# A change to a kernel

A Trainium2 kernel in raw Bass. Each change is traced through the code before it is run; then its result is given, and at the end why.

## The inputs

From the reference program:

~~~python
D_MODEL = 2048
BATCH = 1
SEQ = 256
DEPTH = 1
CHUNK = 64
HEAD_DIM = 128
N_MIX_HEADS = D_MODEL // HEAD_DIM
SB_HEADS = N_MIX_HEADS // 2
RET_HEADS = N_MIX_HEADS - SB_HEADS
SB_WIDTH = SB_HEADS * HEAD_DIM
RET_WIDTH = RET_HEADS * HEAD_DIM
MIX_WIDTH = SB_WIDTH + RET_WIDTH
IN_WIDTH = 3 * SB_WIDTH + 4 * RET_WIDTH
Q_BLOCK = 128
ROPE_THETA = 10000.0
PEER_HEADS = 8
PEER_KEYS = 128
PEER_EXPERTS = PEER_KEYS * PEER_KEYS
PEER_KEY_DIM = 256
PEER_HALF = PEER_KEY_DIM // 2
PEER_TOPK = 16
PEER_TOKEN_BLOCK = 128
LN_EPS = 1e-5
NORM_EPS = 1e-6
DEEPNORM_ALPHA = (2.0 * DEPTH) ** 0.25
DEEPNORM_BETA = (8.0 * DEPTH) ** -0.25
kernel_name = 'hybrid_sb_retention_peer_block'
_drawn_inputs = setup_inputs
def setup_inputs(seed: int = 0) -> dict:
    key = jax.random.key(seed)
    ks = jax.random.split(key, 14)
    f32 = jnp.float32
    def nrm(k, shape, scale):
        return scale * jax.random.normal(k, shape, f32)
    return {
        'x': jax.random.normal(ks[0], (BATCH, SEQ, D_MODEL), f32),
        'w_in': nrm(ks[1], (DEPTH, D_MODEL, IN_WIDTH), D_MODEL ** -0.5),
        'sb_norm_w': 1.0 + nrm(ks[2], (DEPTH, SB_WIDTH), 0.02),
        'ret_norm_w': 1.0 + nrm(ks[3], (DEPTH, RET_WIDTH), 0.02),
        'w_out': nrm(ks[4], (DEPTH, MIX_WIDTH, D_MODEL), DEEPNORM_BETA * MIX_WIDTH ** -0.5),
        'ln1_w': 1.0 + nrm(ks[5], (DEPTH, D_MODEL), 0.02),
        'ln1_b': nrm(ks[6], (DEPTH, D_MODEL), 0.02),
        'w_pq': nrm(ks[7], (DEPTH, D_MODEL, PEER_HEADS * PEER_KEY_DIM), D_MODEL ** -0.5),
        'sub_keys': nrm(ks[8], (DEPTH, PEER_HEADS, 2, PEER_KEYS, PEER_HALF), PEER_HALF ** -0.5),
        'expert_u': nrm(ks[9], (DEPTH, PEER_EXPERTS, D_MODEL), D_MODEL ** -0.5),
        'expert_v': nrm(ks[10], (DEPTH, PEER_EXPERTS, D_MODEL), DEEPNORM_BETA),
        'ln2_w': 1.0 + nrm(ks[11], (DEPTH, D_MODEL), 0.02),
        'ln2_b': nrm(ks[12], (DEPTH, D_MODEL), 0.02),
    }
def setup_inputs(seed=0):
    import zlib
    import numpy as np
    out = dict(_drawn_inputs(seed))
    spreads = {}
    factors = {'ret_norm_w': 3.145, 'ln2_w': 8.46, 'ln2_b': 8.457, 'sb_norm_w': 2.842}
    for name, (base, spread) in spreads.items():
        noise = np.random.default_rng([zlib.crc32(name.encode()), seed]).standard_normal(out[name].shape)
        drawn = base * np.exp(spread * noise) if base else spread * noise
        out[name] = __import__('jax').numpy.asarray(drawn.astype(out[name].dtype))
    for name, factor in factors.items():
        out[name] = (out[name] * factor).astype(out[name].dtype)
    return out
~~~

## The kernel

This version passes the check below. Parts that the changes do not touch are left out, as marked.

~~~python
from contextlib import ExitStack
import numpy as np
import concourse.bass as bass
from concourse import mybir
P = 128
SEQ, D = 256, 2048
TB = SEQ // P
KT = D // P
HD = 128
SBH, RTH = 8, 8
INW = 3 * SBH * HD + 4 * RTH * HD
CHUNK = 64
PH, PKEYS, TOPK = 8, 128, 16
SETS = 2 * PH
EXPERTS = PKEYS * PKEYS
NT = EXPERTS // P
COLS = 512
# ... lines 18 to 26 left out
Q_V = Q_U + NT * 4
RAWS, SPLITS = 4, 4
PAIRS = NT // 2
# ... lines 30 to 39 left out
FULL, PART = 0, 1
HB = P // 2
DENSE = P + HB
OWN = HB // 2
UT = DENSE + OWN
DOT_SLOTS, DOT_AT = 2, 22
DOTS = OWN * PKEYS // P
HI0, LO0, LOD, HID, WCOLS = 0, DENSE, DENSE + P, 2 * DENSE, 2 * DENSE + HB
STEPS = HB
ROW_SLOTS = 3
UNIT, UNITS, RING, AHEAD = 2 * COLS, 4, 12, 8
# ... lines 51 to 58 left out
HELD_AT = NT - HELD
# ... lines 60 to 72 left out
KEPT = (17, 22, 26, 30, 34, 39, 44)
def layer_kernel(nc, x, w_in, sb_norm_w, ret_norm_w, w_out, ln1_w, ln1_b, w_pq, sub_keys,
                 expert_u, expert_v, ln2_w, ln2_b, tables, small_tables, u_tiles, out):
    f32, f32r, u32 = mybir.dt.float32, mybir.dt.float32r, mybir.dt.uint32
    ACT, ALU, AX = mybir.ActivationFunctionType, mybir.AluOpType, mybir.AxisListType
    ctx = ExitStack()
    with ctx:
        base = 16640
        def at(name, shape, dt, offset):
            return nc.alloc_sbuf_tensor_at(name, [P, *shape], dt, offset=offset)
        A_HI, A_LO = base, base + 16384
        RAW, SPL = base + 32768, base + 49152
        KEEP = base + 65536
        W0 = KEEP + 15872
        act_both = at("act_both", [KT, 2, SEQ], f32r, A_HI)
        act_hi, act_lo = act_both[:, :, 0, :], act_both[:, :, 1, :]
        raw = at("raw", [RAWS, 2, COLS], f32, RAW)
        split_hi = at("split_hi", [SPLITS, COLS], f32r, SPL)
        split_lo = at("split_lo", [SPLITS, COLS], f32r, SPL + 8192)
        small = at("small", [2, P], f32, KEEP)
        places = at("places", [TB, P], u32, KEEP + 1024)
        stats = at("stats", [256], f32, KEEP + 4096)
        moments = at("moments", [TB, RTH, 2], f32, W0 + 127616)
# ... lines 96 to 102 stand in the diff
        halves = at("halves", [4, UT], f32, KEEP + 9216)
        dot_rows = at("dot_rows", [DOTS], u32, KEEP + 8192)
        dots = at("dots", [2, DOTS], f32, KEEP + 12800)
        dot_act = at("dot_act", [HB], f32, KEEP + 13056)
        zeros = at("zeros", [4, SEQ], f32, KEEP + 9216)
        wsplit = at("wsplit", [4, WCOLS], f32r, KEEP + 5120)
        wlast = [at(f"wlast{i}", [WCOLS], f32r, KEEP + (1024, 12800)[i]) for i in range(2)]
        wexp = at("wexp", [NT, DENSE], f32, W0)
        v_hi = at("v_hi", [UNITS, UNIT], f32r, SPL)
        v_tiles = [at(f"v_tile{i}", [UNIT], f32, W0 + 98304 + 4096 * i if i < AHEAD else RAW + 4096 * (i - AHEAD))
                   for i in range(RING)]
        v_lo = [at(f"v_lo{i}", [UNIT], f32r, W0 + 98304 + 4096 * i if i < AHEAD else RAW + 4096 * (i - AHEAD))
                for i in range(RING)]
        proj = at("proj", [TB, INW], f32, W0)
        x_nat = at("x_nat", [TB, D], f32, W0 + 57344)
        mixed = at("mixed", [TB, D], f32, W0 + 73728)
        x1_cols = at("x1_cols", [TB, D], f32, W0 + 73728)
        cst = at("cst", [4608], f32, W0 + 90112)
        norm_w = at("norm_w", [D], f32, W0 + 108544)
        qk_t = at("qk_t", [2, 2, SEQ], f32, W0 + 116736)
        z_sb = at("z_sb", [384], f32, W0 + 120832)
        soft_l = at("soft_l", [384], f32, W0 + 122368)
        soft_p = at("soft_p", [384], f32, W0 + 123904)
# ... lines 126 to 135 left out
        keys_t = at("keys_t", [SETS, PKEYS], f32, W0 + 49152)
        keys_nat = at("keys_nat", [SETS, HD], f32, W0 + 90112)
        scores = at("scores", [TB, SETS, PKEYS], f32, W0 + 98304)
        T0 = W0 + 114688
        idx_f = at("idx_f", [TB * PH, 2, TOPK], f32, T0 + 2048)
        best = at("best", [TB * PH, TOPK], f32, T0 + 4096)
        pos_u = at("pos_u", [TB * PH, TOPK], u32, T0 + 5120)
        pos_i = at("pos_i", [2, TB * PH, TOPK], u32, T0 + 8192)
        cand = at("cand", [TOPK, TOPK], f32, T0 + 10240)
        top_v = at("top_v", [2, TOPK], f32, T0 + 11264)
        rest = at("rest", [256], f32, T0 + 11392)
        gsum = at("gsum", [2, TB * PH], f32, T0 + 14464)
        head_s = at("head_s", [2, 2, PKEYS], f32, W0 + 90112)
        head_i = at("head_i", [2, 2, TOPK], u32, W0 + 92160)
        head_b = at("head_b", [2, TOPK], f32, W0 + 92416)
        head_p = at("head_p", [2, TOPK], u32, W0 + 92544)
        row_sum = at("row_sum", [D], f32, A_HI)
        rows = [at(f"rows{i}", [D], f32, (A_HI + 8192, A_HI + 16384, A_HI + 24576)[i]) for i in range(ROW_SLOTS)]
        row_half = at("row_half", [D], f32, A_HI + 16384)
        low_part = at("low_part", [4, COLS], f32, A_HI + 24576)
        low_moved = at("low_moved", [4, COLS], f32, A_HI + 8192)
        ln2w = at("ln2w", [D], f32, W0)
        ln2b = at("ln2b", [D], f32, W0 + 8192)
# ... lines 159 to 166 stand in the diff
        x1_dram = nc.dram_tensor("x1_dram", (P, TB, D), f32, kind="Internal").ap()
        gate_dram = nc.dram_tensor("gate_dram", (P * NT * DENSE, 1), f32, kind="Internal").ap()
        gate_tiles = gate_dram.rearrange("(p n t) a -> p n (t a)", p=P, n=NT)
        act_dram = nc.dram_tensor("act_dram", (P * NT * OWN, 1), f32, kind="Internal").ap()
        gate_runs = gate_dram.rearrange("(p m) a -> p (m a)", p=P)
        act_tiles = act_dram.rearrange("(p n t) a -> p n (t a)", p=P, n=NT)
        ident, iota = small[:, 0, :], small[:, 1, :]
        cos_t = cst[:, 0:256].rearrange("p (b d) -> p b d", b=TB)
        sin_t = cst[:, 256:512].rearrange("p (b d) -> p b d", b=TB)
        decay = cst[:, 512:3584].rearrange("p (h q) -> p h q", h=RTH)
        tri = cst[:, 3584:3712]
        ones = cst[:, 3712:3840]
        causal = cst[:, 3840:4224]
        masked = cst[:, 4224:4608]
        def sem(name):
            return ctx.enter_context(nc.semaphore(name))
        raw_ready = [sem(f"raw_ready{i}") for i in range(RAWS)]
        hi_ready = sem("hi_ready")
        lo_ready = sem("lo_ready")
        split_free = sem("split_free")
        acc_free = sem("acc_free")
        turned = sem("turned")
        turn_hi = sem("turn_hi")
# ... lines 190 to 224 left out
        picked_in, packed_in = sem("picked_in"), sem("packed_in")
# ... lines 226 to 232 left out
        row_in = [sem(f"row_in{i}") for i in range(ROW_SLOTS)]
        row_used, half_moved, own_summed = sem("row_used"), sem("half_moved"), sem("own_summed")
        low_ready, low_out, low_added, own_rows = (
            sem(n) for n in ("low_ready", "low_out", "low_added", "own_rows"))
        low_in = [sem(f"low_in{q}") for q in range(4)]
        shift_ready, last_scaled = sem("shift_ready"), sem("last_scaled")
        y_last = sem("y_last")
        y_ready = sem("y_ready")
        v_chain, a_chain, g_chain = sem("v_chain"), sem("a_chain"), sem("g_chain")
        MEAN, VAR, RSTD, NHALF, SHIFT, BN, TOKEN, PLACE = 0, 16, 48, 80, 112, 160, 240, 242
        class Chain:
            def __init__(self, eng, s):
                self.eng, self.sem, self.n = eng, s, 0
            def step(self, instruction):
                self.n += 1
                instruction.then_inc(self.sem, 1)
                self.eng.wait_ge(self.sem, self.n)
            def add(self, instruction):
                self.n += 1
                instruction.then_inc(self.sem, 1)
        w_in_v = w_in.rearrange("l (k p) n -> (l p) k n", p=P)
        w_out_v = w_out.rearrange("l (k p) n -> (l p) k n", p=P)
# ... lines 255 to 261 stand in the diff
            return f // 2 % 2, (f // 4 * 2 + f % 2) * 4
        def of_unit(u):
            n = u - 2 * HELD_AT
            j, hf = (u // 2, u % 2) if n < 0 else (HELD_AT + n % HELD, n // HELD)
            return v_v[j * P:(j + 1) * P, hf * UNIT:hf * UNIT + UNIT]
        PQ_RAW = Q_PQ // 8 * DMA1
        U_RAW = PQ_RAW + (Q_U - Q_PQ) // 8 * DMA4
        def raw_free_at(k, pair):
            return pair * 8 + (Q_U + 2 * k + 2)
        block = ctx.enter_context(nc.Block())
        @block.sync
        def _(sp):
            def dense(view, first_q, g, wait, col=None, between=None):
                for kk in range(KT // 2):
                    if between:
                        between(kk)
                    if wait or kk >= RAWS:
                        sp.wait_ge(lo_ready, g * KT + first_q + 2 * kk + 2 - 2 * RAWS)
                    sp.dma_start(raw[:, kk % RAWS, :, :],
                                 view[:, 2 * kk:2 * kk + 2, bass.ds(g * COLS if col is None else col, COLS)]
                                 ).then_inc(raw_ready[kk % RAWS], 16)
            def clear_gates(n):
                sp.dma_start(gate_runs[:, bass.ds(n * (4 * SEQ), 4 * SEQ)], zeros[:, :, :].rearrange("p a t -> p (a t)")
# ... lines 285 to 294 left out
            def by_rows(g, wait, between=None):
                for kk in range(KT // 2):
# ... lines 297 to 300 left out
                    sp.dma_start(raw[:, kk % RAWS, :, :], w_pq_v[:, 2 * kk:2 * kk + 2, bass.ds(g * COLS, COLS)]
                                 ).then_inc(raw_ready[kk % RAWS], 16)
            def u_half(i, k):
                sp.dma_start(raw[:, k, :, :].rearrange("p a b -> p (a b)"), u_tiles[bass.ds(i * (RAWS * P) + k * P, P), :]
# ... lines 305 to 318 left out
            with sp.Fori(1, SB_AT) as g:
                piece = bass.ds(g * PIECE - PIECE, PIECE)
# ... lines 321 to 365 left out
            sp.wait_ge(picked_in, 128)
            sp.wait_ge(topk_done, 2)
            sp.wait_ge(x1_out, X1_OUT)
            for g in range(4):
                sp.dma_start(x1_own[OWN * g:OWN * g + OWN, :], x1_dram[P - OWN:P, PART, :]).then_inc(own_in, 16)
            with sp.Fori(DOT_AT - 1, PREFETCH) as i:
                u_pair(i)
            sp.wait_ge(dot_used, 2 * DOTS)
# ... lines 374 to 393 left out
            sp.dma_start(x1_back[HB:P, PART, :], x1_dram[0:HB, PART, :]).then_inc(x1_in, 16)
            sp.dma_start(x1_back[0:HB, PART, :], x1_dram[HB:P, PART, :]).then_inc(x1_in, 16)
# ... lines 396 to 400 left out
            for b, q, ready, count in ((PART, 2, y_last, 1), (PART, 3, y_last, 2), (PART, 0, y_ready, 1),
                                       (PART, 1, y_last, 3), (FULL, 0, y_ready, 2), (FULL, 1, y_ready, 3),
# ... lines 403 to 405 left out
                if b == PART:
# ... lines 407 to 412 left out
        def _(pe):
# ... lines 414 to 450 left out
            def sb_head(it):
                def after(k):
# ... lines 453 to 471 left out
                    if k == AT_VALUES:
                        pe.wait_ge(a_ready, it + 1)
                        pe.wait_ge(o_out, it)
                        v = bass.ds(it * HD + 2 * SBH * HD, HD)
# ... lines 476 to 666 left out
            def value_tile(j, t, first=False):
                pe.wait_ge(w_lo, j + 1)
                for unit in range(2):
                    hi, lo = v_hi[:, (2 * t + unit) % UNITS, :], v_lo[(2 * t + unit) % RING]
                    pe.wait_ge(v_lo_ready, j * 2 + (unit + 1))
                    for q in (2 * unit, 2 * unit + 1):
                        if first:
                            pe.wait_ge(score_free, NT + q - 1)
                        cols = slice(q % 2 * COLS, q % 2 * COLS + COLS)
                        for b in range(TB):
                            last = value_product(wsplit[:, t % 4, :], q, hi[:, cols], lo[:, cols], b, first, False)
# ... lines 678 to 687 left out
            for half in range(2):
                for t in range(HELD):
                    pe.wait_ge(w_lo, HELD_AT + t + 1) if t < 2 else pe.wait_ge(last_w_lo, t - 1)
                    for q in (2 * half, 2 * half + 1):
                        pe.wait_ge(v_lo_ready, HELD_AT * 2 + half * HELD + t + 1)
                        last = held_product(PART, t, q, t == HELD - 1)
# ... lines 694 to 700 left out
        def _(act):
# ... lines 702 to 735 left out
            def to_proj(stride, first):
                def evacuate(g, parity):
                    act.wait_ge(split_free, g * KT + (KT + SPLITS))
                    nc.scalar.activation(proj[:, :, bass.ds(g * (stride * COLS) + first * COLS, COLS)],
# ... lines 740 to 744 left out
            def sb_head(it):
                def after(q):
# ... lines 747 to 765 left out
                    if q == AT_VALUES + 4:
                        act.wait_ge(o_ready, it + 1)
                        nc.scalar.activation(mixed[:, :, bass.ds(it * HD, HD)],
# ... lines 769 to 840 left out
            def stage_set(h, s):
# ... lines 842 to 844 left out
                nc.scalar.activation(head_s[:, s, :, :], sc3[:, bass.ds(h * 2 + s * SETS, 2), :], ACT.Copy
                                     ).then_inc(set_staged, 1)
            def keep_set(h, s):
                n = h + s * PH
                act.wait_ge(ranked, h * 2 + (s + 1))
                nc.scalar.activation(idx_f[:, bass.ds(n, 1), :, :].rearrange("p a c k -> p (a c) k"), head_i[:, s, :, :],
                                     ACT.Copy)
                nc.scalar.activation(best[:, bass.ds(n, 1), :].rearrange("p a k -> p (a k)"), head_b[:, s, :], ACT.Copy)
                nc.scalar.activation(pos_u[:, bass.ds(n, 1), :].rearrange("p a k -> p (a k)"), head_p[:, s, :],
# ... lines 854 to 893 left out
            def gelu(pair, t, bank):
                act.wait_ge(score_free, pair * 2 + (t + 3))
                row = wexp[:, bass.ds(pair * 2 + t, 1), :].rearrange("p a t -> p (a t)")
# ... lines 897 to 899 left out
            def store_act(pair, t, bank):
# ... lines 901 to 903 left out
                nc.scalar.dma_start(act_tiles[:, bass.ds(n, 1), :].rearrange("p a t -> p (a t)"),
# ... lines 905 to 971 left out
            def split_w(pair):
                slot, j = pair % 2 * 2, 2 * pair
                act.wait_ge(applied, pair + 1)
                if pair == 1:
                    for bank in range(4):
                        act.wait_ge(act_out[bank], 16 + 8 * PAIRS)
                    act.wait_ge(score_free, NT + 2)
# ... lines 979 to 1007 left out
            for i in range(2):
                nc.scalar.activation(wlast[i][:, HID:HID + HB], wexp[:, NT - 2 + i, P:DENSE], ACT.Copy)
                nc.scalar.activation(wlast[i][:, HI0:HI0 + DENSE], wexp[:, NT - 2 + i, 0:DENSE], ACT.Copy
# ... lines 1011 to 1021 left out
            def low_to_sbuf(q):
                act.wait_ge(low_ready, q + 1)
                nc.scalar.activation(low_part[0:HB, q, :], ps[0:HB, 4 * PART + q, :], ACT.Copy, scale=1.0 / ALPHA
                                     ).then_inc(low_out, 1)
            def own_to_psum(q):
                act.wait_ge(low_out, q + 1)
                nc.scalar.activation(ps[0:HB, 4 * PART + q, :], row_sum[0:HB, q * COLS:(q + 1) * COLS], ACT.Copy
# ... lines 1029 to 1040 left out
            scaled(PART, 2)
            scaled(PART, 3)
            scaled(PART, 1)
# ... lines 1044 to 1046 left out
        def _(dve):
# ... lines 1048 to 1071 left out
            def sb_head(it):
                def after(q):
# ... lines 1074 to 1076 left out
                    if q == AT_Z + 7:
# ... lines 1078 to 1083 left out
                        vec.tensor_tensor(soft_p[:, :], soft_p[:, :], causal, ALU.mult).then_inc(spm_ready, 1)
# ... lines 1085 to 1087 left out
                    if q == AT_VALUES + 6:
                        dve.wait_ge(o_out, it + 1)
                        for b in range(TB):
                            vec.bn_stats(bn_sb[:, b, bass.ds(it * 6, 6)], mixed[:, b, bass.ds(it * HD, HD)]
# ... lines 1092 to 1101 left out
            def decayed(it):
# ... lines 1103 to 1105 left out
                vec.tensor_tensor(soft_a[:, p, :], ps[:, 5, 0:384], decay[:, it, :], ALU.mult).then_inc(a_ready, 1)
            def sb_variances():
# ... lines 1108 to 1114 left out
                chain.step(vec.tensor_tensor(own, mean, mean, ALU.mult))
                vec.scalar_tensor_tensor(out=own, in0=own, scalar=NORM_EPS, in1=var, op0=ALU.add, op1=ALU.add
                                         ).then_inc(var_ready, 1)
            def sb_norm(b, h):
                dve.wait_ge(rstd_ready, 1)
                r, cols = RSTD + SBH * b + h, slice(h * HD, h * HD + HD)
                vec.scalar_tensor_tensor(out=mixed[:, b, cols], in0=mixed[:, b, cols], scalar=stats[:, r:r + 1],
                                         in1=norm_w[:, cols], op0=ALU.mult, op1=ALU.mult).then_inc(sb_ready, 1)
# ... lines 1123 to 1138 left out
            def norm_step(step):
                b, part = (step // 4, step % 4) if step < TB * 4 else (step - TB * 4, 4)
                if part < 4:
                    if step == 0:
                        dve.wait_ge(rstd_ready, 2)
                    for it in (2 * part, 2 * part + 1):
                        r = RSTD + RTH * b + it
                        chain.add(vec.tensor_scalar(m4[:, b, SBH + it, :], m4[:, b, SBH + it, :],
                                                    moments[:, b, it, 0:1], stats[:, r:r + 1],
                                                    ALU.subtract, ALU.mult))
                else:
# ... lines 1150 to 1152 left out
                    vec.tensor_tensor(mixed[:, b, ret], mixed[:, b, ret], proj[:, b, INW - RTH * HD:INW], ALU.mult
# ... lines 1154 to 1191 left out
            def residual(g, blocks=range(TB)):
# ... lines 1193 to 1200 left out
                chain.step(vec.scalar_tensor_tensor(out=part, in0=part, scalar=ALPHA, in1=ps[:, 2 * s + b0:2 * s + b1, :],
                                                    op0=ALU.mult, op1=ALU.add))
# ... lines 1203 to 1219 left out
            def block_var(b):
                dve.wait_ge(v_chain, chain.n)
                chain.step(vec.bn_aggr(stats[:, MEAN + 2 * b:MEAN + 2 * b + 2], stats[:, BN + 24 * b:BN + 24 * b + 24]))
                vec.tensor_scalar(stats[:, VAR + b:VAR + b + 1], stats[:, MEAN + 2 * b + 1:MEAN + 2 * b + 2], LN_EPS, None,
                                  ALU.add).then_inc(var_ready, 1)
            def center(n, c0, c1):
                blk, cols = n % 2, slice(n // 2 * 1024, n // 2 * 1024 + 1024)
                part = x_piece(x_nat, n)[:, P * c0:P * c1]
                chain.add(vec.scalar_tensor_tensor(out=part, in0=part, scalar=stats[:, MEAN + 2 * blk:MEAN + 2 * blk + 1],
                                                   in1=ln_w[:, cols][:, P * c0:P * c1], op0=ALU.subtract, op1=ALU.mult))
            def to_columns(n, c0, c1):
                blk, cols = n % 2, slice(n // 2 * 1024, n // 2 * 1024 + 1024)
                dve.wait_ge(v_chain, chain.n)
                some = slice(P * c0, P * c1)
                vec.scalar_tensor_tensor(out=x_piece(x1_cols, n)[:, some], in0=x_piece(x_nat, n)[:, some],
                                         scalar=stats[:, RSTD + blk:RSTD + blk + 1], in1=ln_b[:, cols][:, some],
                                         op0=ALU.mult, op1=ALU.add).then_inc(x1_ready, 1)
# ... lines 1237 to 1284 left out
                def add(self, instruction):
                    self.n += 1
                    instruction.then_inc(v_chain, 1)
                    return self.n
# ... lines 1289 to 1296 left out
            def rank_set(lc, h, s, pair=None):
                n = h * 2 + s
                cols = [head_s[:, s, c, :] for c in range(2)]
# ... lines 1300 to 1305 left out
                top = [lc.add(vec.max(top_v[:, c, 0:8], cols[c])) for c in range(2)]
                left = []
                for c in range(2):
                    lc.until(top[c])
                    lc.add(vec.max_index(head_i[:, s, c, 0:8], top_v[:, c, 0:8], cols[c]))
                    left.append(lc.add(vec.match_replace(half_rest[c], top_v[:, c, 0:8], cols[c], LOWEST)))
# ... lines 1312 to 1347 left out
            def dot(j, slot, half):
                cols = slice(half * UNIT, half * UNIT + UNIT)
                part = u_slots[slot][:, cols]
                vec.scalar_tensor_tensor(out=part, in0=part, scalar=1.0, in1=x1_own[:, cols], op0=ALU.mult, op1=ALU.mult,
                                         accum_out=dots[:, half, bass.ds(j, 1)]).then_inc(dot_used, 1)
# ... lines 1353 to 1363 left out
            def softmax_start():
                dve.wait_ge(set_kept, TB * PH + 2)
                chain.step(vec.tensor_tensor(rest[:, 0:P], ident, iota, ALU.mult))
                chain.step(vec.tensor_reduce(stats[:, TOKEN:TOKEN + 1], rest[:, 0:P], AX.X, ALU.add))
                chain.step(vec.tensor_scalar(stats[:, TOKEN + 1:TOKEN + 2], stats[:, TOKEN:TOKEN + 1], float(P), None, ALU.add))
                chain.add(vec.tensor_scalar(stats[HB:HB + OWN, PLACE:PLACE + 1], stats[HB:HB + OWN, TOKEN:TOKEN + 1],
                                            float(HB), None, ALU.subtract))
                chain.add(vec.tensor_scalar(stats[HB + OWN:P, PLACE:PLACE + 1], stats[HB + OWN:P, TOKEN:TOKEN + 1],
                                            float(HB + OWN), None, ALU.subtract))
                chain.step(vec.tensor_copy(gsum[:, 0, :], best[:, :, 0]))
                vec.tensor_tensor(best[:, :, :], best[:, :, :], gsum[:, 0, :].unsqueeze(2)
                                  .to_broadcast([P, TB * PH, TOPK]), ALU.subtract).then_inc(best_ready, 1)
                chain.step(vec.tensor_scalar(pos_i[:, 0, :, :], pos_u[:, :, :], 4, None, ALU.logical_shift_right))
                chain.step(vec.tensor_scalar(pos_i[:, 1, :, :], pos_u[:, :, :], TOPK - 1, None, ALU.bitwise_and))
                chain.step(vec.tensor_copy(ps[:, 6, :],
# ... lines 1379 to 1385 left out
            def decode(lc, m, s):
                pair = m + (SOFT + 2)
                def compare(h):
                    row = ps[:, 6, bass.ds(m * 2 * TOPK + h * TB * PH * TOPK, 2 * TOPK)]
# ... lines 1390 to 1392 left out
                def select(h):
                    o4 = onehot[h].rearrange("p (a k) j -> p a k j", a=2)
                    return lc.add(vec.tensor_tensor(o4, o4, idx_f[:, bass.ds(m * 2, 2), h, :].unsqueeze(2)
                                                    .to_broadcast([P, 2, TOPK, TOPK]), ALU.mult))
                def collect(h):
                    dst = pick_n[:, h, :, :].rearrange("p b k -> p (b k)")
                    return lc.add(vec.tensor_reduce(dst[:, bass.ds(m * 2 * TOPK, 2 * TOPK)], onehot[h], AX.X,
                                                    ALU.add))
                compared = [compare(h) for h in range(2)]
                lc.until(compared[1])
                selected = [select(h) for h in range(2)]
                add_halves(pair - 1, -1, 1 + 2 * s)
                lc.until(selected[1])
                collected = [collect(h) for h in range(2)]
                add_halves(pair - 1, 0, 2 - 2 * s)
                lc.until(collected[1])
            with dve.Fori(0, TB * PH // 4) as i:
                lc = LoopChain(i, c1, 2 * DEC_STEPS)
                for s in range(2):
                    decode(lc, i * 2 + s, s)
                assert lc.n == 2 * DEC_STEPS
            chain.n += TB * PH // 2 * DEC_STEPS
            def softmax_end():
                dve.wait_ge(exp_ready, 1)
                chain.step(vec.tensor_reduce(gsum[:, 0, :], best[:, :, :], AX.X, ALU.add))
                chain.step(vec.reciprocal(gsum[:, 1, :], gsum[:, 0, :]))
                vec.tensor_tensor(pick_n[:, 2, :, :].rearrange("p b (h k) -> p (b h) k", k=TOPK), best[:, :, :],
                                  gsum[:, 1, :].unsqueeze(2).to_broadcast([P, TB * PH, TOPK]), ALU.mult
                                  ).then_inc(topk_done, 1)
# ... lines 1422 to 1443 stand in the diff
            softmax_end()
            places_out()
            add_halves(PAIRS_A - 1, -1, 1)
            dve.wait_ge(lo_ready, Q_U + 8 * PAIRS_A)
            add_halves(PAIRS_A - 1, 0, 2)
            for k in range(2):
                split_u(PAIRS_A, 2 * k)
                split_u(PAIRS_A, 2 * k + 1)
            dve.wait_ge(x1_out, X1_OUT)
            dve.wait_ge(picked_in, 128)
            with dve.Fori(PAIRS_A // 2, DOT_AT // 2) as i:
                for s in range(2):
                    u_pair(i * 2 + s, s)
            dve.wait_ge(own_in, 64)
            with dve.Fori(DOT_AT // 2, (DOT_AT + DOTS) // 2) as i:
                for s in range(2):
                    u_pair(i * 2 + s, s, i * 2 + (s - DOT_AT))
            dve.wait_ge(dot_used, 2 * DOTS)
            vec.tensor_tensor(dots[:, 0, :], dots[:, 0, :], dots[:, 1, :], ALU.add).then_inc(dot_summed, 1)
            with dve.Fori((DOT_AT + DOTS) // 2, PAIRS // 2 - 1) as i:
                for s in range(2):
                    u_pair(i * 2 + s, s)
            u_pair(PAIRS - 2, 0)
            split_two(PAIRS - 1, 1, 2)
            split_two(PAIRS - 1, 1, 3)
            add_halves(PAIRS - 1, 0, 2)
            def split_w(pair):
                slot, j = pair % 2 * 2, 2 * pair
                dve.wait_ge(w_hi, 2 * pair + 2)
                vec.tensor_tensor(wsplit[:, slot:slot + 2, LO0:LO0 + DENSE], wexp[:, j:j + 2, :],
                                  wsplit[:, slot:slot + 2, HI0:HI0 + DENSE].bitcast(f32), ALU.subtract).then_inc(w_lo, 2)
            def split_v(unit):
                dve.wait_ge(v_hi_ready, unit + 1)
                vec.tensor_tensor(v_lo[unit % RING][:, :], v_tiles[unit % RING][:, :],
                                  v_hi[:, unit % UNITS, :].bitcast(f32), ALU.subtract).then_inc(v_lo_ready, 1)
            def weigh_dots():
                dve.wait_ge(dot_in, 64)
                for half in range(2):
                    some = slice(half * HB + OWN, half * HB + HB)
                    vec.tensor_tensor(picked_w[some, :], dot_act[some, :], picked_gate[some, :], ALU.mult
                                      ).then_inc(dot_weighed, 1)
            def weigh(k):
                part = slice(k * W_GROUP, (k + 1) * W_GROUP)
                dve.wait_ge(act_in[k % 2], 16 * W_GROUP * (k // 2 + 1))
                for half in range(2):
                    some = slice(half * HB, half * HB + OWN)
                    vec.tensor_tensor(picked_w[some, part], picked_act[some, part], picked_gate[some, part], ALU.mult
                                      ).then_inc(weight_ready, 1)
# ... lines 1492 to 1498 stand in the diff
                if j == 0:
                    vec.tensor_scalar(row_sum[:, :], row, weight, None, ALU.mult).then_inc(row_used, 1)
                else:
                    dve.wait_ge(row_used, j)
                    vec.scalar_tensor_tensor(out=row_sum[:, :], in0=row, scalar=weight, in1=row_sum[:, :],
                                             op0=ALU.mult, op1=ALU.add).then_inc(row_used, 1)
            split_w(0)
            for unit in range(3):
                split_v(unit)
            add_halves(PAIRS - 1, 1, 3)
            split_v(3)
            done = 0
            for pair in range(1, HELD_AT // 2):
                split_w(pair)
                for n in range(4):
                    split_v(4 * pair + n)
                    if (n == 1 or n == 3 and pair % 12 == 8) and pair > FIRST_STEP and done < STEPS:
                        if done == 0:
                            weigh_dots()
                        add_row(done)
                        done += 1
            assert done == STEPS, done
            for i in range(2):
                dve.wait_ge(last_w_hi, i + 1)
                vec.tensor_tensor(wlast[i][:, LO0:LO0 + DENSE], wexp[:, NT - 2 + i, :],
# ... lines 1524 to 1531 left out
            def summed(b, q):
                if b == PART:
# ... lines 1534 to 1538 left out
                chain.step(vec.scalar_tensor_tensor(out=acc, in0=x1_back[:, b, q * COLS:(q + 1) * COLS], scalar=ALPHA,
                                                    in1=acc, op0=ALU.mult, op1=ALU.add))
                at_q = BN + 24 * b + 6 * q
                chain.add(vec.bn_stats(stats[:, at_q:at_q + 6], acc))
            def end_var(b):
                dve.wait_ge(v_chain, chain.n)
                chain.step(vec.bn_aggr(stats[:, MEAN + 2 * b:MEAN + 2 * b + 2], stats[:, BN + 24 * b:BN + 24 * b + 24]))
                vec.tensor_scalar(stats[:, VAR + b:VAR + b + 1], stats[:, MEAN + 2 * b + 1:MEAN + 2 * b + 2], LN_EPS, None,
                                  ALU.add).then_inc(var_ready, 1)
            def end_shift(b):
                dve.wait_ge(rstd_ready, RSTDS + (1 if b == PART else 2))
                mean = MEAN + 2 * b
                vec.scalar_tensor_tensor(out=stats[:, SHIFT + b:SHIFT + b + 1], in0=stats[:, mean:mean + 1], scalar=-1.0,
                                         in1=stats[:, RSTD + b:RSTD + b + 1], op0=ALU.mult, op1=ALU.mult
                                         ).then_inc(shift_ready, 1)
            def end_norm(b, q):
                acc, cols = ps[:, 4 * b + q, :], slice(q * COLS, (q + 1) * COLS)
                chain.step(vec.scalar_tensor_tensor(out=acc, in0=acc, scalar=stats[:, MEAN + 2 * b:MEAN + 2 * b + 1],
                                                    in1=ln2w[:, cols], op0=ALU.subtract, op1=ALU.mult))
                vec.scalar_tensor_tensor(out=y_out[:, b, cols], in0=acc, scalar=stats[:, RSTD + b:RSTD + b + 1],
                                         in1=ln2b[:, cols], op0=ALU.mult, op1=ALU.add).then_inc(y_ready, 1)
            dve.wait_ge(x1_in, X1_IN)
            dve.wait_ge(ln2_in, 32)
            for q in range(4):
                summed(PART, q)
            end_var(PART)
            summed(FULL, 0)
            end_shift(PART)
# ... lines 1567 to 1569 left out
            end_norm(PART, 0)
# ... lines 1571 to 1574 left out
        def _(pool):
            chain = Chain(pool, g_chain)
            eng = nc.gpsimd
            eng.memset(stats[:, NHALF:NHALF + 32], -0.5).then_inc(halfexp, 1)
            eng.memset(zeros[:, :, :], 0.0).then_inc(zeros_ready, 1)
            eng.memset(scales[:, 0:1], SCALE).then_inc(scales_ready, 1)
            eng.memset(scales[:, 1:2], 1.0).then_inc(scales_ready, 1)
            def stage_head(it):
                pool.wait_ge(qk_turned, it)
                qk = proj[:, :, 0:2 * SBH * HD].rearrange("p b (a c) -> p a b c", a=2)
                eng.tensor_tensor(stage[:, :, :, :], qk[:, :, :, bass.ds(it * HD, HD)],
                                  scales[:, :].unsqueeze(2).unsqueeze(3).to_broadcast([P, 2, TB, HD]), ALU.mult
# ... lines 1587 to 1590 left out
            def rotary(kind, b, g):
# ... lines 1592 to 1595 left out
                chain.add(eng.tensor_tensor(rot[:, 1, :, 0:half], xs[:, :, half:HD],
                                            sin_t[:, b:b + 1, 0:half].to_broadcast([P, RTH, half]), ALU.mult))
                in_tile(g, 6)
                chain.add(eng.tensor_tensor(rot[:, 1, :, half:HD], xs[:, :, 0:half],
                                            sin_t[:, b:b + 1, half:HD].to_broadcast([P, RTH, half]), ALU.mult))
                in_tile(g, 9)
                chain.step(eng.tensor_tensor(rot[:, 0, :, :], xs,
                                             cos_t[:, b:b + 1, :].to_broadcast([P, RTH, HD]), ALU.mult))
                in_tile(g, 13)
                eng.tensor_tensor(xs, rot[:, 0, :, :], rot[:, 1, :, :], ALU.add).then_inc(rot_ready, 1)
# ... lines 1606 to 1621 left out
            def end_affine(b, q, n):
                pool.wait_ge(last_scaled, SHIFTS + n + 1)
                part, cols = y_out[:, b, q * COLS:(q + 1) * COLS], slice(q * COLS, (q + 1) * COLS)
                chain.step(eng.tensor_tensor(part, part, ln2w[:, cols], ALU.mult))
                eng.tensor_tensor(part, part, ln2b[:, cols], ALU.add).then_inc(y_last, 1)
            pool.wait_ge(halfexp, 1)
            for n in range(6):
                pool.wait_ge(var_ready, n + 1)
                first, w = ((0, 16), (0, 16), (0, 1), (1, 1), (PART, 1), (FULL, 1))[n]
                eng.tensor_tensor(stats[:, RSTD + first:RSTD + first + w], stats[:, VAR + first:VAR + first + w],
                                  stats[:, NHALF:NHALF + w], ALU.pow).then_inc(rstd_ready, 1)
                if n == 1:
                    pool.wait_ge(norms_in, 32)
                    for b in range(TB):
# ... lines 1636 to 1638 left out
                        cols = slice(INW - RTH * HD, INW)
                        eng.tensor_tensor(proj[:, b, cols], proj[:, b, cols], norm_w[:, SBH * HD:D], ALU.mult
                                          ).then_inc(gate_weighted, 1)
                if n == 3:
                    def split_lo_u(pair, q):
                        pool.wait_ge(hi_ready, pair * 8 + (Q_U + q + 1))
                        eng.tensor_tensor(split_lo[:, q % SPLITS, :], raw[:, q // 2, q % 2, :],
                                          split_hi[:, q % SPLITS, :].bitcast(f32), ALU.subtract).then_inc(lo_ready, 1)
                    pool.wait_ge(lo_ready, Q_RANK)
                    with pool.Fori(Q_RANK // 8, Q_U // 8) as i:
                        for q in range(8):
                            pool.wait_ge(hi_ready, i * 8 + (q + 1))
                            eng.tensor_tensor(split_lo[:, q % SPLITS, :], raw[:, q // 2, q % 2, :],
# ... lines 1652 to 1656 left out
                            split_lo_u(i, q)
                    per_head = (TOPK, PACKED)
                    def load_u_row(j):
                        if j >= DOT_SLOTS:
                            pool.wait_ge(dot_used, 2 * (j - DOT_SLOTS) + 2)
                        eng.indirect_dma_start(u_slots[j % DOT_SLOTS][:, :], None, u_v,
                                               bass.IndirectOffsetOnAxis(ap=dot_rows[:, j:j + 1], axis=0)
                                               ).then_inc(u_row_in[j % DOT_SLOTS], 16)
                    def rows_at(h, b, k):
                        n = h * sum(per_head) + b * TOPK + k - h * TOPK
                        j = DOT_SLOTS + (n - 24) // 6
                        return j if n >= 24 and n % 6 == 0 and j < DOTS else 0
                    def scatter(h, b):
                        for k in range(h * TOPK, h * TOPK + per_head[b]):
                            eng.indirect_dma_start(gate_dram,
                                                   bass.IndirectOffsetOnAxis(ap=places[:, b, k:k + 1], axis=0),
                                                   pick_n[:, 2, b, k:k + 1], None, compute_op=ALU.add
                                                   ).then_inc(scattered[b], 16)
                            if rows_at(h, b, k):
                                load_u_row(rows_at(h, b, k))
                    pool.wait_ge(places_ready, 1)
                    pool.wait_ge(topk_done, 2)
# ... lines 1679 to 1688 stand in the diff
                    by_head = pick_n[:, 2, PART, :].rearrange("p (h k) -> p h k", h=PH)
                    eng.dma_start(by_head[HB:P, :, 0:PACKED], by_head[0:HB, :, PACKED:TOPK]).then_inc(packed_in, 16)
                    pool.wait_ge(zeroed, 16 * ZEROS)
                    for j in range(DOT_SLOTS):
                        load_u_row(j)
                    for h in range(PH):
                        for b in range(TB):
                            if h:
                                pool.wait_ge(scattered[b], 16 * per_head[b] * h)
                            elif b == PART:
                                pool.wait_ge(packed_in, 32)
                            scatter(h, b)
                    for j in range(DOT_SLOTS + (PH * sum(per_head) - 24) // 6, DOTS):
                        load_u_row(j)
                    for b in range(TB):
                        pool.wait_ge(scattered[b], 16 * per_head[b] * PH)
                    def load_gates(pair):
                        slot = pair % GATE_SLOTS
                        eng.dma_start(gates[slot][:, :, :], gate_tiles[:, 2 * pair:2 * pair + 2, :]).then_inc(gate_in[slot], 16)
                    def apply_gates(pair):
                        slot = pair % GATE_SLOTS
                        pool.wait_ge(gate_in[slot], 16 * (pair // GATE_SLOTS + 1))
                        pool.wait_ge(gelu_done, pair * 2 + 2)
                        part = wexp[:, 2 * pair:2 * pair + 2, :]
                        eng.tensor_tensor(part, part, gates[slot][:, :, :], ALU.mult).then_inc(applied, 1)
                        pool.wait_ge(applied, pair + 1)
                        if pair + GATE_SLOTS < PAIRS:
                            load_gates(pair + GATE_SLOTS)
# ... lines 1717 to 1730 stand in the diff
                    def move_dots():
                        pool.wait_ge(dot_gelu, 1)
                        for g in range(4):
                            to = slice(g // 2 * HB + OWN, g // 2 * HB + P // 2)
                            eng.dma_start(dot_act[to, g % 2 * DOTS:g % 2 * DOTS + DOTS],
                                          dots[OWN * g:OWN * g + OWN, 0, :]).then_inc(dot_in, 16)
                    for slot in range(GATE_SLOTS):
                        load_gates(slot)
                    for pair in range(APPLIED_AHEAD):
                        apply_gates(pair)
                    pool.wait_ge(v_free, 1)
                    for j in range(2):
                        load_row(j)
                    for bank in range(4):
                        pool.wait_ge(act_out[bank], 16 + 8 * PAIRS)
                    for k in range(2):
                        load_acts(k)
                    for j in range(2, ROW_SLOTS):
                        load_row(j)
                    move_dots()
                    acts_landed(0)
                    pair = APPLIED_AHEAD
                    for k in range(1, W_GROUPS):
# ... lines 1754 to 1756 left out
                        for j in range(k * W_GROUP + ROW_SLOTS - W_GROUP, k * W_GROUP + ROW_SLOTS):
# ... lines 1758 to 1763 left out
                    eng.dma_start(row_half[0:HB, :], row_sum[HB:P, :]).then_inc(half_moved, 16)
                    pool.wait_ge(half_moved, 16)
                    eng.tensor_tensor(row_sum[0:HB, :], row_sum[0:HB, :], row_half[0:HB, :], ALU.add).then_inc(own_summed, 1)
                    pool.wait_ge(x1_in, X1_IN)
                    for q in range(4):
                        part = x1_back[HB:P, PART, q * COLS:(q + 1) * COLS]
                        pool.wait_ge(low_in[q], 16)
                        eng.tensor_tensor(part, part, low_moved[HB:P, q, :], ALU.add).then_inc(low_added, 1)
                if n == RSTDS:
                    end_affine(PART, 2, 0)
                    end_affine(PART, 3, 1)
            end_affine(PART, 1, 2)
# ... lines 1776 to 1798 left out
_INS = ["x", "w_in", "sb_norm_w", "ret_norm_w", "w_out", "ln1_w", "ln1_b", "w_pq", "sub_keys",
        "expert_u", "expert_v", "ln2_w", "ln2_b"]
# ... lines 1801 to 1815 left out
~~~

## The check

Each version is built for the chip and then run in the instruction-level simulator with its race detector on. The run must end, and the outputs must be finite and agree with the reference within bounds. A version can fail by a data race, a semaphore race, a deadlock, NaN or inf, wrong values, a read of memory that it has not written, or a refusal by the build. The simulator fills memory that was never written with NaN and refuses most reads of bytes that still belong to an earlier tile.

## Change 1, to the kernel above

~~~diff
--- before.py
+++ after.py
@@ -96,7 +96,7 @@
         soft_a = at("soft_a", [2, 384], f32, KEEP + 5120)
         pick_n = at("pick_n", [3, TB, P], f32, KEEP + 5120)
         gates = [at(f"gates{i}", [2, DENSE], f32, KEEP + (1024, 2560, 13312)[i]) for i in range(GATE_SLOTS)]
-        picked = at("picked", [3, HB], u32, KEEP + 14848)
+        picked = at("picked", [2, HB], u32, KEEP + 14848)
         picked_gate = at("picked_gate", [HB], f32, KEEP + 15616)
         picked_act = at("picked_act", [HB], f32, KEEP + 12544)
         picked_w = at("picked_w", [HB], f32, KEEP + 12288)
@@ -159,8 +159,8 @@
         x1_back = at("x1_back", [TB, D], f32, W0 + 16384)
         y_out = at("y_out", [TB, D], f32, W0 + 65536)
         end_hi = at("end_hi", [HELD, 4, COLS], f32r, W0 + 32768)
-        places_f = at("places_f", [4, P], f32, T0)
-        places_u = at("places_u", [4, P], u32, T0 + 2048)
+        places_f = at("places_f", [2, P], f32, T0)
+        places_u = at("places_u", [2, P], u32, T0 + 2048)
         x1_own = at("x1_own", [D], f32, W0 + 98304 + 8192)
         u_slots = [at(f"u_rows{i}", [D], f32, W0 + 98304 + 16384 + 8192 * i) for i in range(DOT_SLOTS)]
         ps = ctx.enter_context(nc.psum_tensor("ps", [P, 8, COLS], f32))
@@ -255,7 +255,6 @@
         w_pq_v = w_pq.rearrange("l (k p) n -> (l p) k n", p=P)
         u_v = expert_u.rearrange("l e d -> (l e) d")
         v_v = expert_v.rearrange("l e d -> (l e) d")
-        v_halves = expert_v.rearrange("l e (h d) -> (l e h) d", h=2)
         def x_piece(ap, n):
             return ap[:, n % 2, n // 2 * 1024:n // 2 * 1024 + 1024]
         def fill_place(f):
@@ -1422,22 +1421,19 @@
             def places_out():
                 chain.add(vec.scalar_tensor_tensor(out=places_f[HB:P, 0, :], in0=pick_n[HB:P, 0, PART, :], scalar=float(P),
                                                    in1=pick_n[HB:P, 1, PART, :], op0=ALU.mult, op1=ALU.add))
-                chain.step(vec.scalar_tensor_tensor(out=places_f[HB:P, 2, :], in0=pick_n[HB:P, 0, PART, :], scalar=float(OWN),
+                chain.step(vec.scalar_tensor_tensor(out=places_f[HB:P, 1, :], in0=pick_n[HB:P, 0, PART, :], scalar=float(OWN),
                                                     in1=stats[HB:P, PLACE:PLACE + 1].to_broadcast([HB, P]),
                                                     op0=ALU.mult, op1=ALU.add))
                 for b in range(TB):
                     chain.add(vec.scalar_tensor_tensor(
                         out=pick_n[:, 0, b, :], in0=pick_n[:, 0, b, :], scalar=float(DENSE),
                         in1=stats[:, TOKEN + b:TOKEN + b + 1].to_broadcast([P, P]), op0=ALU.mult, op1=ALU.add))
-                chain.step(vec.scalar_tensor_tensor(out=places_f[HB:P, 2, :], in0=pick_n[HB:P, 1, PART, :],
-                                                    scalar=float(NT * OWN), in1=places_f[HB:P, 2, :],
+                chain.step(vec.scalar_tensor_tensor(out=places_f[HB:P, 1, :], in0=pick_n[HB:P, 1, PART, :],
+                                                    scalar=float(NT * OWN), in1=places_f[HB:P, 1, :],
                                                     op0=ALU.mult, op1=ALU.add))
                 chain.step(vec.scalar_tensor_tensor(out=pick_n[:, 1, :, :], in0=pick_n[:, 1, :, :], scalar=float(NT * DENSE),
                                                     in1=pick_n[:, 0, :, :], op0=ALU.mult, op1=ALU.add))
-                chain.add(vec.tensor_copy(places_f[HB:P, 3, :], places_f[HB:P, 0, :]))
-                chain.add(vec.tensor_scalar(places_f[HB:P, 1, :], places_f[HB:P, 0, :], 2.0, 1.0, ALU.mult, ALU.add))
                 dve.wait_ge(v_chain, chain.n)
-                chain.step(vec.tensor_scalar(places_f[HB:P, 0, :], places_f[HB:P, 0, :], 2.0, None, ALU.mult))
                 vec.tensor_copy(places_u[HB:P, :, :], places_f[HB:P, :, :]).then_inc(places_ready, 1)
                 vec.tensor_copy(places[:, :, :], pick_n[:, 1, :, :]).then_inc(topk_done, 1)
             assert SOFT + 1 + TB * PH // 2 == PAIRS_A - 1
@@ -1492,7 +1488,7 @@
             def add_row(j):
                 if j % W_GROUP == 0:
                     weigh(j // W_GROUP)
-                dve.wait_ge(row_in[j % ROW_SLOTS], 32 * (j // ROW_SLOTS + 1))
+                dve.wait_ge(row_in[j % ROW_SLOTS], 16 * (j // ROW_SLOTS + 1))
                 dve.wait_ge(weight_ready, 2 * (j // W_GROUP) + 2)
                 dve.wait_ge(dot_weighed, 2)
                 row, weight = rows[j % ROW_SLOTS][:, :], picked_w[:, j:j + 1]
@@ -1679,10 +1675,10 @@
                     for half in range(2):
                         to, cols = slice(half * HB, half * HB + HB), slice(half * HB, half * HB + HB)
                         eng.dma_start(picked_gate[to, :], pick_n[HB:P, 2, PART, cols]).then_inc(picked_in, 16)
-                        eng.dma_start(picked[to, :, :], places_u[HB:P, 0:3, cols]).then_inc(picked_in, 16)
+                        eng.dma_start(picked[to, :, :], places_u[HB:P, 0:2, cols]).then_inc(picked_in, 16)
                     for g in range(4):
                         eng.dma_start(dot_rows[OWN * g:OWN * g + OWN, :],
-                                      places_u[P - OWN:P, 3, DOTS * g:DOTS * g + DOTS]).then_inc(picked_in, 16)
+                                      places_u[P - OWN:P, 0, DOTS * g:DOTS * g + DOTS]).then_inc(picked_in, 16)
                     by_head = places[:, PART, :].rearrange("p (h k) -> p h k", h=PH)
                     eng.dma_start(by_head[HB:P, :, 0:PACKED], by_head[0:HB, :, PACKED:TOPK]).then_inc(packed_in, 16)
                     pool.wait_ge(picked_in, 128)
@@ -1717,14 +1713,13 @@
                     def load_row(j):
                         if j >= ROW_SLOTS:
                             pool.wait_ge(row_used, j - ROW_SLOTS + 1)
-                        for h in range(2):
-                            eng.indirect_dma_start(rows[j % ROW_SLOTS][:, h * UNIT:h * UNIT + UNIT], None, v_halves,
-                                                   bass.IndirectOffsetOnAxis(ap=picked[:, h, j:j + 1], axis=0)
-                                                   ).then_inc(row_in[j % ROW_SLOTS], 16)
+                        eng.indirect_dma_start(rows[j % ROW_SLOTS][:, :], None, v_v,
+                                               bass.IndirectOffsetOnAxis(ap=picked[:, 0, j:j + 1], axis=0)
+                                               ).then_inc(row_in[j % ROW_SLOTS], 16)
                     def load_acts(k):
                         for j in range(k * W_GROUP, (k + 1) * W_GROUP):
                             eng.indirect_dma_start(picked_act[:, j:j + 1], None, act_dram,
-                                                   bass.IndirectOffsetOnAxis(ap=picked[:, 2, j:j + 1], axis=0)
+                                                   bass.IndirectOffsetOnAxis(ap=picked[:, 1, j:j + 1], axis=0)
                                                    ).then_inc(act_in[k % 2], 16)
                     def acts_landed(k):
                         pool.wait_ge(act_in[k % 2], 16 * W_GROUP * (k // 2 + 1))
~~~

### Trace

1. The hunks in order.
   - `picked` goes from `[3, HB]` to `[2, HB]` u32 at KEEP+14848.
   - `places_f` and `places_u` go from 4 rows to 2 rows, at T0 and T0+2048.
   - The view `v_halves` is removed.
   - In `places_out`, the activation place moves from row 2 to row 1. The copy to row 3, the 2e+1 into row 1 and the doubling of row 0 are removed, so three `v_chain` increments go.
   - In `add_row`, the `row_in` target per use goes from 32 to 16.
   - The picking DMAs on Pool copy rows 0:2 into `picked`, and `dot_rows` reads row 0 in place of row 3.
   - `load_row` makes one indirect DMA of `[P, 2048]` from `v_v` with column 0 of `picked`. `load_acts` uses column 1.

2. Sizes and neighbours. HB = 64, OWN = 32, DENSE = 192, DOTS = 32*128/128 = 32.
   - `picked` is 2*64*4 = 512 bytes, KEEP+14848 to 15360. It was 768 bytes, up to `picked_gate` at 15616. `gates2` ends at 13312 + 2*192*4 = 14848. Nothing new is overlapped.
   - `places_f` covers T0 to T0+1024 and `places_u` covers T0+2048 to T0+3072. Both are subsets of the former ranges.

3. Are both rows of `places_f` written before `vec.tensor_copy(places_u[HB:P, :, :], places_f[HB:P, :, :])`? Row 0 gets `pick_n[0]*128 + pick_n[1]` by `chain.add`. Row 1 gets key0*32 + PLACE by `chain.step`, then `key1 * float(NT * OWN) + row 1` by another `chain.step`. Partitions 64 to 127 of both rows are covered, and those are the partitions that the copy reads. No unwritten byte is read.

4. Does removing the last `chain.step` expose a DVE read-after-write? The Trainium skill's VectorE page says that a same-engine read after write is not safe without a semaphore. Call the chain count c on entry.
   - Row 0 makes c+1. The first row 1 write makes c+2 and waits for c+2.
   - The two `pick_n[:, 0]` updates make c+3 and c+4. The row 1 update makes c+5 and waits for c+5.
   - The `pick_n[:, 1]` update makes c+6 and waits for c+6. The retained `dve.wait_ge(v_chain, chain.n)` asks for c+6 again.

   Each of the six instructions gives one increment, so c+6 needs all of them complete, whatever their order. The copy to `places_u` and the copy of `pick_n[:, 1, :, :]` to `places` both follow that wait. The row 1 in-place update follows the wait for c+2. The read hazards are closed.

5. Is there a write-after-read hazard on `pick_n`? The loop overwrites `pick_n[:, 0, b, :]`, which row 0 and the first row 1 operation read. Both have finished at c+2. The overwrite of `pick_n[:, 1, :, :]` comes after the wait for c+5, by which point the row 1 update that reads `pick_n[HB:P, 1, PART, :]` is complete. Closed by the two `chain.step` calls.

6. Does another user of `v_chain` rely on the three lost increments? `Chain.n` is counted in Python per instruction, so later steps such as those in `summed` and `end_var` follow the new count. The printed `decode` loop runs before `places_out`, with c1 as its base. No printed wait uses a literal count for `v_chain`.

7. Are the values in row 0 right for `dot_rows`? Formerly row 3 was a copy of the undoubled row 0, so it held e = 128*key0 + key1. Row 0 now keeps e because the doubling is gone. The read is `places_u[P - OWN:P, 0, DOTS * g:DOTS * g + DOTS]`, partitions 96 to 127, with columns 0:32, 32:64, 64:96 and 96:128. Each is shaped `[32, 32]`, and the destination partitions are 32g to 32g+31. `load_u_row` indexes `u_v` by expert, so e is the right index. The largest e is 16383, in bounds and exact in fp32.

8. Do the picking copies match in shape and count? `picked[to, :, :]` is `[64, 2, 64]` and `places_u[HB:P, 0:2, cols]` is `[64, 2, 64]`, for half 0 and half 1. All 128 partitions and both rows of `picked` are filled. The increments on `picked_in` are 2*(16+16) + 4*16 = 128, which `pool.wait_ge(picked_in, 128)` and the waits on SP and DVE need in full. The source write is ordered by `pool.wait_ge(places_ready, 1)`.

9. Could `u_slots[0]`, at W0+114688 = T0, overwrite `places_u` while it is being picked? `load_u_row` for j = 0 and 1 comes after `pool.wait_ge(picked_in, 128)` in Pool's program, so those DMAs have landed. DVE's read of `places_f`, also under the slot, is finished at `places_ready`. No overlap in time.

10. Is the row gather equivalent? Before, index 2e+h into `(l e h) d` rows of 1024 gave half h of expert e. Now index e into `v_v`, `(l e) d` rows of 2048, gives the whole row. The destination `rows[j % 3][:, :]` has 2048 floats, 8192 bytes per partition, which is each slot's size: A_HI+8192, 16384 and 24576. The operand form matches `load_u_row`'s gather from the equally shaped `u_v`. The skill's DMA page puts indirect DMAs on GPSIMD, which is where this one is issued. The source is f32 and so is the destination, so there is no cast. A repeated expert in different partitions is only a repeated source, which that page allows.

11. Walk the `row_in` counts.
    - j = 0: slot 0 gets 16 and DVE waits for 16*(0+1) = 16.
    - j = 3: Pool waits for `row_used` 1, slot 0 reaches 32 and DVE waits for 32.
    - j = 31: slot 1, the 11th use, so 176; DVE waits for 16*(10+1) = 176.
    - j = 63: slot 0, the 22nd use, so 352; DVE waits for 16*22 = 352.

    Can a later DMA on the same slot fill an earlier count? Row j+3 is issued only after `row_used` is j+1, which needs row j consumed, which followed its own full wait. One DMA is in flight per semaphore, and each target is its full completion. Every row has landed before it is read.

12. Can a slot be overwritten while read? `pool.wait_ge(row_used, j - ROW_SLOTS + 1)` is j-2, the count after row j-3 is consumed. In `add_row`, `row_used` rises by one per row and each waits for j before the next accumulation, so the count is ordered. Closed.

13. Does `load_acts` read the right column? `picked[:, 1, j:j + 1]` now holds key0*32 + PLACE + key1*NT*OWN, formerly column 2. NT is 128, so the stride is 4096. The largest is 127*32 + 31 + 127*4096 = 524287, and `act_dram` has 128*128*32 = 524288 entries. In bounds. `acts_landed` and `weigh` keep their `act_in` counts, and `load_acts` still issues one DMA per j.

14. Are there stale users? No printed line names `v_halves`, row 2 or 3 of `places_u`, or column 2 of `picked`. Lines 1754-1756 and 1758-1763 are left out, so any wait on `row_in` there cannot be checked; the printed consumer in `add_row` is consistent.

15. The riskiest new access is the single gather into `rows`, together with the halved wait. It is closed by `dve.wait_ge(row_in[j % ROW_SLOTS], 16 * (j // ROW_SLOTS + 1))` against one increment of 16 per row, with reuse held by `row_used`. The shortened chain in `places_out` is closed by the wait for c+6. The indices and shapes agree, so the forecast is that the version passes, with the left-out lines as the remaining doubt.

Verdict before the run: it passes the check (chance of passing: 95 in 100).

### Result

The version passed the check. It also gave the right result on a Trainium2 chip.

## Why change 1 passed

A near version read memory that it had not written, or went out of bounds:

~~~text
RuntimeError: Attempt to read data for sbuf tensor places_f_147 (id: 104) accessed memory that's potentially conflicting with
  - norm_w_105 (line 82, 
~~~

From that version to this one:

~~~diff
--- before.py
+++ after.py
@@ -160,6 +160,6 @@
         y_out = at("y_out", [TB, D], f32, W0 + 65536)
         end_hi = at("end_hi", [HELD, 4, COLS], f32r, W0 + 32768)
-        places_f = at("places_f", [3, P], f32, T0)
-        places_u = at("places_u", [3, P], u32, T0 + 2048)
+        places_f = at("places_f", [2, P], f32, T0)
+        places_u = at("places_u", [2, P], u32, T0 + 2048)
         x1_own = at("x1_own", [D], f32, W0 + 98304 + 8192)
         u_slots = [at(f"u_rows{i}", [D], f32, W0 + 98304 + 16384 + 8192 * i) for i in range(DOT_SLOTS)]
~~~

The tightest place is `vec.tensor_copy(places_u[HB:P, :, :], places_f[HB:P, :, :])`: it reads every declared row, whichever rows later code uses. In this version `places_f` is `[2, P]`. Row 0 is written from `pick_n`, row 1 by two chained operations, all on `[HB:P]`, and `dve.wait_ge(v_chain, chain.n)` waits for them. Declared, written and read rows therefore agree.

The near version differs only in declaring `[3, P]`. Nothing then writes row 2, at T0+1024 to T0+1536. T0 is W0+114688, so those bytes are W0+115712 to W0+116224, inside `norm_w` (W0+108544 to W0+116736). The message names a read of `places_f` conflicting with `norm_w`; the reading instruction is not printed, but this whole-tensor copy is the likely one. The rule comes from the check and its message: most reads of bytes that still belong to an earlier tile are refused.

The merged gather is also balanced by the code: one increment of 16 per row meets `16 * (j // ROW_SLOTS + 1)`, and `row_used` holds back slot reuse. The skill's DMA page supports waiting for the full increment. This version also gave the right result on the chip.

The trace in hindsight. Step 3 decided it: it asked whether both rows of `places_f` are written before the whole-tensor copy, the exact point on which the near version fails. Recounted: c+6 in step 4, 128 on `picked_in`, 176 and 352 on `row_in`, and 16383 and 524287 as largest indices. Step 14 left open any `row_in` wait in the left-out lines; the pass shows none there that breaks the run. Step 3 did not mention that row 2 would have overlapped `norm_w`, which it did not need.

To carry over. When rows of a staging tensor are dropped or renumbered, compare its declared row count with the rows written before any `[:, :]` read of it, then recheck each consumer's row index and semaphore total.
